# A change to a kernel

A Trainium2 kernel in Tile for eight cores. Each change is traced through the code before it is run; then its result is given, and at the end why.

## The inputs

From the reference program:

~~~python
D_MODEL = 1024
BATCH = 1
SEQ = 512
DEPTH = 2
CHUNK = 64
EPS = 1e-6
ATT_HEAD_DIM = 64
ATT_Q_HEADS = 8
ATT_KV_HEADS = 2
ATT_GROUP = ATT_Q_HEADS // ATT_KV_HEADS
WINDOW = 128
SGU_BLOCK = 128
SGU_GROUPS = 8
SGU_GROUP_DIM = 64
SGU_WIDTH = SGU_GROUPS * SGU_GROUP_DIM
Q_W = ATT_Q_HEADS * ATT_HEAD_DIM
KV_W = ATT_KV_HEADS * ATT_HEAD_DIM
IN_W = Q_W + 2 * KV_W + 2 * SGU_WIDTH
MIX_W = Q_W + SGU_WIDTH
D_FF = 4 * D_MODEL
kernel_name = "hybrid_swa_sink_alibi_gmlp_block"
_drawn_inputs = setup_float32
def setup_float32(seed: int = 0) -> dict:
    key = jax.random.key(0)
    ks = jax.random.split(key, 12)
    f32 = jnp.float32
    x = jax.random.normal(ks[0], (BATCH, SEQ, D_MODEL), f32)
    norm_mix = 1.0 + 0.05 * jax.random.normal(ks[1], (DEPTH, D_MODEL), f32)
    w_in = jax.random.normal(ks[2], (DEPTH, D_MODEL, IN_W), f32) * D_MODEL ** -0.5
    sinks = 0.5 * jax.random.normal(ks[3], (DEPTH, ATT_Q_HEADS), f32)
    w_s = jax.random.normal(ks[4], (DEPTH, SGU_GROUPS, SGU_BLOCK, SGU_BLOCK), f32) * SGU_BLOCK ** -0.5
    b_s = 1.0 + 0.1 * jax.random.normal(ks[5], (DEPTH, SGU_GROUPS, SGU_BLOCK), f32)
    w_o = jax.random.normal(ks[6], (DEPTH, MIX_W, D_MODEL), f32) * MIX_W ** -0.5
    norm_ffn = 1.0 + 0.05 * jax.random.normal(ks[7], (DEPTH, D_MODEL), f32)
    w_up = jax.random.normal(ks[8], (DEPTH, D_MODEL, D_FF), f32) * D_MODEL ** -0.5
    w_down = jax.random.normal(ks[9], (DEPTH, D_FF, D_MODEL), f32) * D_FF ** -0.5
    norm_final = 1.0 + 0.05 * jax.random.normal(ks[10], (D_MODEL,), f32)
    return {"x": x, "norm_mix": norm_mix, "w_in": w_in, "sinks": sinks,
            "w_s": w_s, "b_s": b_s, "w_o": w_o, "norm_ffn": norm_ffn,
            "w_up": w_up, "w_down": w_down, "norm_final": norm_final}
def setup_float32(seed=0):
    import zlib
    import numpy as np
    out = dict(_drawn_inputs(seed))
    spreads = {}
    factors = {'sinks': 6.901}
    for name, (base, spread) in spreads.items():
        noise = np.random.default_rng([zlib.crc32(name.encode()), seed]).standard_normal(out[name].shape)
        drawn = base * np.exp(spread * noise) if base else spread * noise
        out[name] = __import__('jax').numpy.asarray(drawn.astype(out[name].dtype))
    for name, factor in factors.items():
        out[name] = (out[name] * factor).astype(out[name].dtype)
    return out
def setup_inputs():
    return {k: jnp.asarray(v).astype(jnp.bfloat16) for k, v in setup_float32(0).items()}
~~~

## The kernel

This version passes the check below.

~~~python
import numpy as np
import ml_dtypes
import concourse.bass as bass
from concourse import mybir
BF = mybir.dt.bfloat16
F32 = mybir.dt.float32
ALU = mybir.AluOpType
ACTF = mybir.ActivationFunctionType
AX = mybir.AxisListType
C8 = ("core_a", "core_b", "hbm")
NG = 4
F = 72
FS = 65
EPS = 1e-6
GC = 0.7978845608028654
def input_shard_spec():
    return {
        "x": (None, None, C8),
        "norm_mix": (None, C8),
        "norm_ffn": (None, C8),
        "norm_final": (C8,),
        "sinks": (None, C8),
        "w_s": (None, C8, None, None),
        "b_s": (None, C8, None),
        "w_o": (None, None, C8),
        "w_up": (None, None, C8),
        "w_down": (None, C8, None),
    }
def _bias_table():
    q = np.arange(64)[:, None]
    k = np.arange(128)[None, :]
    dist = np.abs(q + 64 - k).astype(np.float32)
    both = np.concatenate([np.concatenate([dist[:, 64:], dist[:, :64]], 1), dist], 0)
    tab = np.zeros((8, 128, 2, 128), np.float32)
    for h in range(8):
        b = -8.0 * (2.0 ** -(h + 1)) * both
        tab[h, :, 0] = b
        first = b.copy()
        first[0:64, 64:128] = -1e31
        tab[h, :, 1] = first
    return tab.reshape(8, 128, 256).astype(ml_dtypes.bfloat16)
class Bank:
    def __init__(self, dt):
        self.dt, self.t, self.idx = dt, None, None
class Op:
    __slots__ = ("fifo", "i", "durs", "fn", "r", "w", "alloc", "free", "g", "bias", "preds", "succs", "prio", "start",
                 "end", "eng", "after", "dma", "inst", "name", "ready")
class Graph:
    def __init__(self):
        self.ops, self.writers = [], {}
    def op(self, name, durs, fn, r=(), w=(), alloc=None, free=(), g=0, after=0.0, dma=0.0, fifo=False):
        o = Op()
        o.fifo = fifo
        durs = DUR.get(name, durs)
        o.i, o.name, o.durs, o.fn, o.r, o.w = len(self.ops), name, durs, fn, list(r), list(w)
        o.alloc, o.free, o.g, o.after, o.dma = alloc, list(free), g, after, dma
        o.inst, o.succs = None, []
        for k in o.w:
            self.writers.setdefault(k, []).append(o)
        self.ops.append(o)
        return o
    def link(self):
        for o in self.ops:
            o.preds = []
            for k in o.r:
                for p in self.writers[k]:
                    if p is not o:
                        o.preds.append(p)
                        p.succs.append(o)
    def schedule(self, stagger, weights):
        for o in reversed(self.ops):
            d = min(o.durs.values()) + (o.dma + 0.9 if o.dma else 0.15)
            o.prio = d + max((s.prio for s in o.succs), default=0.0)
        for o in self.ops:
            o.bias = o.prio - stagger * o.g + weights.get(o.name, 0.0) if o.name not in FIXED else FIXED[o.name]
        free = {"PE": 0.0, "ACT": 0.0, "DVE": 0.0, "POOL": 0.0, "SP": 0.0}
        dma_free, lanes = 0.0, []
        queue = [o for o in self.ops if o.fifo]
        head = {o.i: n for n, o in enumerate(queue)}
        nq = 0
        banks = [0.0] * 8
        missing = {o.i: len(o.preds) for o in self.ops}
        ready, order = [], []
        def arrive(o):
            o.ready = {}
            for e in o.durs:
                t = o.after
                for p in o.preds:
                    hop = 0.02 if p.dma else (0.06 if p.eng == e else (0.2 if p.eng == "PE" else 0.13))
                    t = max(t, p.end + hop)
                o.ready[e] = t
            ready.append(o)
        for o in self.ops:
            if not o.preds:
                arrive(o)
        while ready:
            best = None
            bank_t = min(banks)
            cand = []
            for o in ready:
                e_best = None
                if o.fifo and head[o.i] != nq:
                    continue
                for e, d in o.durs.items():
                    s = max(free[e], o.ready[e])
                    if o.alloc is not None:
                        s = max(s, bank_t)
                    if o.dma and e != "POOL" and len(lanes) >= 8:
                        s = max(s, lanes[-8])
                    if e_best is None or s + d < e_best[0]:
                        e_best = (s + d, s, e)
                cand.append((e_best[1], e_best[2], o))
            lo = min(c[0] for c in cand)
            best = max((c for c in cand if c[0] <= lo + 1e-9), key=lambda c: c[2].bias)
            s, e, o = best
            ready.remove(o)
            o.start, o.eng = s, e
            o.end = s + o.durs[e]
            free[e] = o.end
            if o.alloc is not None:
                b = max((i for i in range(8) if banks[i] <= s + 1e-9), key=lambda i: banks[i])
                o.alloc.idx = b
                banks[b] = 1e9
            for f in o.free:
                banks[f.idx] = o.end + 0.15
            if o.dma:
                ds = max(o.end + (0.45 if e == "POOL" else 0.65), dma_free)
                dma_free = ds + o.dma
                o.end = dma_free + (0.3 if e == "POOL" else 0.95)
                if e != "POOL":
                    lanes.append(o.end)
                if o.fifo:
                    nq += 1
            order.append(o)
            for q in o.succs:
                missing[q.i] -= 1
                if missing[q.i] == 0:
                    arrive(q)
        assert len(order) == len(self.ops)
        order.sort(key=lambda o: (o.start, o.i))
        return max(o.end for o in self.ops), order
DUR = {
    'add': {'DVE': 0.202},
    'bna': {'DVE': 0.075},
    'bns': {'DVE': 0.135},
    'dg': {'DVE': 0.163},
    'dnev': {'ACT': 0.478, 'DVE': 0.6},
    'evA': {'ACT': 0.304, 'DVE': 0.325},
    'evB': {'DVE': 0.258},
    'exp': {'ACT': 0.387},
    'fcp': {'DVE': 0.131, 'ACT': 0.16},
    'gate': {'DVE': 0.196},
    'gel': {'DVE': 0.202},
    'gin': {'DVE': 0.202},
    'hsq': {'ACT': 0.307, 'DVE': 0.202},
    'mev': {'DVE': 0.131, 'ACT': 0.16},
    'npay': {'DVE': 0.196, 'ACT': 0.293},
    'nsq': {'ACT': 0.2, 'DVE': 0.202},
    'osc': {'ACT': 0.198, 'DVE': 0.192},
    'ptev': {'ACT': 0.158, 'DVE': 0.131},
    'qkev': {'ACT': 0.264, 'DVE': 0.198},
    'rbev': {'ACT': 0.158, 'DVE': 0.198},
    'rl': {'DVE': 0.075},
    'rz': {'DVE': 0.335},
    'smax': {'DVE': 0.263},
    'st': {'DVE': 0.077},
    'tanh': {'ACT': 0.2},
    'usq': {'ACT': 0.251},
    'vn': {'DVE': 0.223},
    'vw': {'ACT': 0.147, 'DVE': 0.085, 'POOL': 0.176},
    'wst': {'DVE': 0.25},
    'x0': {'ACT': 0.158, 'DVE': 0.198},
    'trqk': {'PE': 0.14},
    'sc': {'PE': 0.16},
    'trp': {'PE': 0.07},
    'trm': {'PE': 0.07},
    'pv': {'PE': 0.1},
    'nst': {'PE': 0.04},
    'up': {'PE': 1.07},
    'dn': {'PE': 1.07},
    'inA': {'PE': 0.79},
    'inB': {'PE': 0.54},
    'wo': {'PE': 0.54},
    'sum': {'PE': 0.54},
}
FIXED = {"warm": -1e6, "lda": 1e3, "table": 500.0}
STAGGER = 1.0
WEIGHTS = {}
def kernel(tc, ins, outs):
    build(tc, ins, outs)
def build(tc, ins, outs):
    nc = tc.nc
    out = outs[0]
    G = Graph()
    SYNC = mybir.DependencyInfo(mybir.DependencyClass.Sync, mybir.DependencyReason.DATA)
    ET = mybir.EngineType
    import contextlib
    with contextlib.ExitStack() as es:
        kp = es.enter_context(tc.sbuf_pool(name="keep", bufs=1))
        pp = es.enter_context(tc.psum_pool(name="ps", bufs=1))
        def keep(shape, dt, name):
            return kp.tile(shape, dt, name=name, tag=name)
        def lazy(shape, dt, name, tag=None):
            box = []
            def get():
                if not box:
                    box.append(kp.tile(shape, dt, name=name, tag=tag or name))
                return box[0]
            return get
        def engine(o):
            return {"ACT": nc.scalar, "DVE": nc.vector, "POOL": nc.gpsimd, "PE": nc.tensor, "SP": nc.sync}[o.eng]
        XG = {(l, g): keep([128, 8, F], F32, f"xg{l}{g}") for l in range(3) for g in range(NG)}
        XF = {(l, g): keep([128, 8, F], F32, f"xf{l}{g}") for l in range(2) for g in range(NG)}
        MG = {(l, g): keep([128, 8, 128], BF, f"mg{l}{g}") for l in range(2) for g in range(NG)}
        RV = {(l, g): keep([128, 8, 128], BF, f"rv{l}{g}") for l in range(2) for g in range(NG)}
        W_IN = [keep([128, 8, 320], BF, f"win{l}") for l in range(2)]
        W_O = [keep([128, 8, 128], BF, f"wo{l}") for l in range(2)]
        W_UP = [keep([128, 8, 512], BF, f"wup{l}") for l in range(2)]
        W_DN = [keep([128, 4, 1024], BF, f"wdn{l}") for l in range(2)]
        xin = keep([128, NG, 128], BF, "xin")
        gm = keep([128, 2], BF, "gm")
        gf = keep([128, 2], BF, "gf")
        gl = keep([128, 1], BF, "gl")
        bias = keep([128, 2, 128], BF, "bias")
        sink = keep([128, 2], BF, "sink")
        wsl = keep([128, 2, 128], BF, "wsl")
        bsb = keep([128, 2], BF, "bsb")
        ident = keep([128, 128], BF, "ident")
        ones = keep([128, 128], BF, "ones")
        zeroT = keep([64, 64], BF, "zeroT")
        mhalf = keep([128, 1], F32, "mhalf")
        gm32 = keep([128, 2], F32, "gm32")
        gf32 = keep([128, 2], F32, "gf32")
        gl32 = keep([128, 1], F32, "gl32")
        bs32 = keep([128, 2], F32, "bs32")
        sk32 = keep([128, 2], F32, "sk32")
        WST = keep([128, 2, 128], BF, "wst")
        TSC = {(l, g): keep([128, 129], F32, f"tsc{l}{g}") for l in range(2) for g in range(NG)}
        btab = nc.inline_tensor(_bias_table(), name="alibi_bias")
        cc_box, sems, gates = [], [], []
        def PE(name, dur, fn, **kw):
            return G.op(name, {"PE": dur}, lambda o: fn(), **kw)
        def load(name, dma, dst, src, key, after=0.0, eng="SP"):
            def run(o):
                to, frm = dst, src
                if callable(src):
                    to, frm = src()
                    to = dst if to is None else to
                d = engine(o).dma_start(out=to, in_=frm)
                done = [q for q in gates if q.end <= o.start]
                if after > 0 and done:
                    gate = max(done, key=lambda q: q.end)
                    tc.add_manual_dep(d.ins, gate.inst.ins.name, SYNC, reason="load order")
                return d
            return G.op(name, {eng: {"ldp": 1.41, "ldd": 0.46}.get(name, 0.38)}, run, w=[key], after=after, dma=dma, fifo=eng == "SP")
        def send(name, dst, src_fn, key_in, key_out, g, cols=None, a2a=False):
            def run(o):
                cc, s = cc_box[0], sems.pop()
                if a2a:
                    inc = cc.remote_dma_broadcast_einops(dst[:], src_fn()[:], remote_sem=s, rearrange="R p S f -> S p R f")
                else:
                    d = dst[:] if cols is None else dst[:, :, 0:cols]
                    inc = cc.remote_dma_broadcast_einops(d, src_fn()[:], remote_sem=s, repeat="R p f -> S p R f")
                cc.wait_inc(s, inc, acquire=[dst[:]])
            return G.op(name, {"POOL": 0.06}, run, r=key_in, w=[key_out], g=g, dma=0.74)
        def win_segment(l, i, eng):
            pid = get_pid(eng)
            kvh = pid // 4
            src = ins["w_in"][l].rearrange("(k p) n -> p k n", p=128)
            off = (pid * 64, kvh * 64 + 512, kvh * 64 + 640, pid * 64 + 768, pid * 64 + 1280)[i]
            return W_IN[l][:, :, i * 64:(i + 1) * 64], src[:, :, bass.ds(off, 64)]
        def win_key(l, i):
            return ("winA", l) if i < 3 else ("winB", l)
        load("ld", 0.74, xin[:], ins["x"][0].rearrange("(n p) d -> p n d", p=128), "xin")
        pids = {}
        def get_pid(eng):
            if eng not in pids:
                pids[eng] = (nc.scalar if eng == "ACT" else nc.sync).partition_id()
            return pids[eng]
        load("lda", 0.11, gm[:], ins["norm_mix"].rearrange("l d -> d l"), "gm", eng="ACT")
        load("lda", 0.06, sink[:], ins["sinks"].rearrange("l o -> o l").to_broadcast([128, 2]), "sink", eng="ACT")
        G.op("table", {"ACT": 1.28}, lambda o: None, after=0.01)
        for i in range(5):
            load("ldp" if i == 0 else "ldd", 0.73, None, lambda i=i: win_segment(0, i, "SP"), win_key(0, i))
        load("ldd", 0.18, bias[:].rearrange("p a b -> p (a b)"),
             lambda: (None, btab[bass.ds(get_pid("SP"), 1)].rearrange("a p f -> p (a f)")), "bias")
        for name, dma, dst, src in (("wsl", 0.37, wsl, ins["w_s"].rearrange("l o i j -> i (l o) j")),
                                    ("bsb", 0.11, bsb, ins["b_s"].rearrange("l o i -> i (l o)")),
                                    ("gf", 0.11, gf, ins["norm_ffn"].rearrange("l d -> d l"))):
            load("ld", dma, dst[:], src, name, 4.5)
        def load_wo(l, after):
            for half in range(2):
                load("ld", 0.74, W_O[l][half * 64:(half + 1) * 64],
                     ins["w_o"][l][half * 512:(half + 1) * 512, :].rearrange("(k p) n -> p k n", p=64), ("wo", l),
                     after + half * 1.4 if after else 0.0)
        def load_wup(l, after, step=1.4):
            src = ins["w_up"][l].rearrange("(k p) n -> p k n", p=128)
            for i in range(4):
                load("ld", 0.77, W_UP[l][:, i * 2:i * 2 + 2], src[:, i * 2:i * 2 + 2], ("wup", l), after + step * i)
        def load_wdn(l, after, step=1.4):
            src = ins["w_down"][l].rearrange("(k p) n -> p k n", p=128)
            for i in range(4):
                load("ld", 0.77, W_DN[l][:, i], src[:, i], ("wdn", l), after + step * i)
        load_wo(0, 7.0)
        load_wup(0, 9.0, 1.0)
        load_wdn(0, 13.0, 1.2)
        load("ld", 0.06, gl[:], ins["norm_final"].rearrange("(d o) -> d o", o=1), "gl", 17.5)
        t = 18.0
        for i in range(5):
            load("ldp" if i == 0 else "ldd", 0.73, None, lambda i=i: win_segment(1, i, "SP"), win_key(1, i), t)
            t += 1.4
        load_wo(1, t)
        load_wup(1, t + 3)
        load_wdn(1, t + 9)
        def c_ident(o):
            nc.gpsimd.memset(ident[:], 0.0)
            return nc.gpsimd.affine_select(out=ident[:], in_=ident[:], compare_op=ALU.not_equal, fill=1.0, base=0,
                                           pattern=[[-1, 128]], channel_multiplier=1)
        G.op("c", {"POOL": 0.6}, c_ident, w=["ident"])
        def c_const(o):
            nc.vector.memset(ones[:], 1.0)
            nc.vector.memset(zeroT[:], 0.0)
            nc.vector.memset(mhalf[:], -0.5)
            for l in range(2):
                nc.vector.memset(WST[64:128, l, 0:64], 0.0)
        G.op("c", {"DVE": 0.6}, c_const, w=["ones", "zeroT", "mhalf", "wst_z"])
        wb = Bank(F32)
        def warm():
            for i in range(4):
                j = nc.tensor.matmul(wb.t[:, 0:128], lhsT=ones[:], rhs=ones[:], start=True, stop=True)
            return j
        for i in range(14):
            PE("warm", 0.43, warm, r=["ones"], w=["warm"], alloc=wb if i == 0 else None, free=[wb] if i == 13 else [])
        def castop(dst, src, kin, kout, after=0.0):
            G.op("cast", {"DVE": 0.07}, lambda o: nc.vector.tensor_copy(dst, src), r=[kin], w=[kout], after=after)
        castop(gm32[:], gm[:], "gm", "gm32")
        castop(gf32[:], gf[:], "gf", "gf32", 12.0)
        castop(gl32[:], gl[:], "gl", "gl32", 26.0)
        G.op("cast", {"DVE": 0.07}, lambda o: nc.vector.tensor_scalar(
            out=bs32[:], in0=bsb[:], scalar1=0.5, scalar2=None, op0=ALU.mult), r=["bsb"], w=["bs32"], after=11.5)
        def c_sink(o):
            nc.vector.tensor_scalar(out=sk32[:], in0=sink[:], scalar1=-1.0, scalar2=None, op0=ALU.mult)
            for l in range(2):
                for g in range(NG):
                    nc.vector.tensor_copy(TSC[l, g][:, 128:129], sk32[:, l:l + 1])
        G.op("c", {"DVE": 0.8}, c_sink, r=["sink"], w=["sk32"])
        for l in range(2):
            b = Bank(BF)
            PE("tr", 0.1, lambda b=b, l=l: nc.tensor.transpose(b.t[:, 0:128], wsl[:, l, :], ident[:]),
               r=["wsl", "ident"], w=[("wsp", l)], alloc=b, after=10.8)
            def wsc(o, b=b, l=l):
                nc.vector.tensor_scalar(out=WST[0:64, l, :], in0=b.t[0:64, 0:128], scalar1=0.5, scalar2=None, op0=ALU.mult)
                return nc.vector.tensor_scalar(out=WST[64:128, l, 64:128], in0=b.t[64:128, 64:128], scalar1=0.5,
                                               scalar2=None, op0=ALU.mult)
            G.op("wst", {"DVE": 0.3}, wsc, r=[("wsp", l), "wst_z"], w=[("wst", l)], free=[b])
        X = {}
        def pow_op(name, src, src_key, out_key, tag, g):
            r = lazy([128, 1], F32, tag)
            G.op(name, {"POOL": 0.51}, lambda o: nc.gpsimd.tensor_tensor(out=r()[:], in0=src()[:], in1=mhalf[:], op=ALU.pow),
                 r=[src_key, "mhalf"], w=[out_key], g=g)
            return r
        def mean_sq(tag, buf, key, g):
            st = lazy([128, 1], F32, tag)
            G.op("st", {"DVE": 0.08}, lambda o: nc.vector.tensor_reduce(
                out=st()[:], in_=buf[:, :, 64:65].rearrange("p r o -> p (r o)"), axis=AX.X, op=ALU.add),
                r=[key], w=[("st", tag)], g=g)
            return st
        def norm_send(x, xkey, gain, gkey, dst, okey, g, tag, final=False):
            sq = lazy([128, 128], BF, f"sq{tag}", f"sq{g}")
            pay = lazy([128, FS], F32, f"pay{tag}")
            b = Bank(F32)
            G.op("nsq", {"ACT": 0.21}, lambda o: nc.scalar.activation(sq()[:], x()[:], ACTF.Square)
                 if o.eng == "ACT" else nc.vector.tensor_tensor(out=sq()[:], in0=x()[:], in1=x()[:], op=ALU.mult),
                 r=[xkey], w=[("sq", tag)], g=g)
            PE("nst", 0.06, lambda: nc.tensor.matmul(b.t[:, 0:1], lhsT=sq()[:], rhs=ones[:, 0:1], start=True, stop=True),
               r=[("sq", tag), "ones"], w=[("sps", tag)], alloc=b, g=g)
            G.op("nstat", {"DVE": 0.07}, lambda o: nc.vector.tensor_scalar(
                out=pay()[:, 64:65], in0=b.t[:, 0:1], scalar1=1.0 / 1024, scalar2=EPS / 8, op0=ALU.mult, op1=ALU.add),
                r=[("sps", tag)], w=[("pay", tag)], free=[b], g=g)
            def scaled(o, dst_ap):
                if o.eng == "DVE":
                    return nc.vector.tensor_scalar(out=dst_ap, in0=x()[:], scalar1=gain, scalar2=None, op0=ALU.mult)
                return nc.scalar.activation(dst_ap, x()[:], ACTF.Copy, scale=gain)
            if not final:
                G.op("npay", {"DVE": 0.2, "ACT": 0.3}, lambda o: scaled(o, pay()[:, 0:64].bitcast(BF)),
                     r=[xkey, gkey], w=[("pay", tag)], g=g)
            else:
                xb = lazy([128, 128], BF, f"xb{tag}")
                b2 = Bank(BF)
                G.op("npay", {"DVE": 0.2, "ACT": 0.3}, lambda o: scaled(o, xb()[:]), r=[xkey, gkey], w=[("xb", tag)], g=g)
                PE("tr", 0.09, lambda: nc.tensor.transpose(b2.t[:, 0:128], xb()[:], ident[:]),
                   r=[("xb", tag)], w=[("xbt", tag)], alloc=b2, g=g)
                G.op("fcp", {"DVE": 0.14, "ACT": 0.2}, lambda o: copy(o, pay()[:, 0:64].bitcast(BF), b2.t[:, 0:128]),
                     r=[("xbt", tag)], w=[("pay", tag)], free=[b2], g=g)
            send("sx", dst, pay, [("pay", tag)], okey, g, cols=FS)
        def copy(o, dst, src):
            if o.eng == "ACT":
                return nc.scalar.copy(dst, src)
            return (nc.gpsimd if o.eng == "POOL" else nc.vector).tensor_copy(dst, src)
        for g in range(NG):
            b2 = Bank(BF)
            PE("tr", 0.09, lambda b2=b2, g=g: nc.tensor.transpose(b2.t[:, 0:128], xin[:, g, :], ident[:]),
               r=["xin", "ident"], w=[("x0p", g)], alloc=b2, g=g)
            x0 = lazy([128, 128], F32, f"x0_{g}")
            G.op("x0", {"DVE": 0.16, "ACT": 0.2}, lambda o, b2=b2, x0=x0: copy(o, x0()[:], b2.t[:, 0:128]),
                 r=[("x0p", g)], w=[("x", 0, g)], free=[b2], g=g)
            X[g] = (x0, ("x", 0, g))
            norm_send(x0, ("x", 0, g), gm32[:, 0:1], "gm32", XG[0, g], ("xg", 0, g), g, f"i{g}")
        QKV, QKT = {}, {}
        def s0(l, g):
            T = f"{l}{g}"
            st = mean_sq(f"stg{T}", XG[l, g], ("xg", l, g), g)
            r = pow_op("pow", st, ("st", f"stg{T}"), ("r", l, g), f"r{T}", g)
            xk = lambda k: XG[l, g][:, k, 0:64].bitcast(BF)
            ba, bb = Bank(F32), Bank(F32)
            def proj(b, c0, n):
                for k in range(8):
                    i = nc.tensor.matmul(b.t[:, 0:n], lhsT=xk(k), rhs=W_IN[l][:, k, c0:c0 + n], start=(k == 0), stop=(k == 7))
                return i
            PE("inA", 0.78, lambda: proj(ba, 0, 192), r=[("xg", l, g), ("winA", l)], w=[("qkvp", l, g)], alloc=ba, g=g)
            PE("inB", 0.52, lambda: proj(bb, 192, 128), r=[("xg", l, g), ("winB", l)], w=[("uvp", l, g)], alloc=bb, g=g)
            qkv = lazy([128, 192], BF, f"qkv{T}")
            QKV[l, g] = qkv
            def ev(o):
                if o.eng == "ACT":
                    return nc.scalar.activation(qkv()[:], ba.t[:, 0:192], ACTF.Copy, scale=r()[:])
                return nc.vector.tensor_scalar(out=qkv()[:], in0=ba.t[:, 0:192], scalar1=r()[:], scalar2=None, op0=ALU.mult)
            G.op("evA", {"ACT": 0.33, "DVE": 0.28}, ev, r=[("qkvp", l, g), ("r", l, g)], w=[("qkv", l, g)], free=[ba], g=g)
            uv = lazy([128, 128], F32, f"uv{T}", f"uv{g}")
            usq = lazy([128, 128], F32, f"usq{T}", f"usq{g}")
            G.op("evB", {"DVE": 0.2}, lambda o: nc.vector.tensor_scalar(
                out=uv()[:], in0=bb.t[:, 0:128], scalar1=r()[:], scalar2=None, op0=ALU.mult),
                r=[("uvp", l, g), ("r", l, g)], w=[("uv", l, g)], g=g)
            G.op("usq", {"ACT": 0.3}, lambda o: nc.scalar.activation(usq()[:], bb.t[:, 0:128], ACTF.Square, scale=r()[:]),
                 r=[("uv", l, g)], w=[("usq", l, g)], free=[bb], g=g)
            bt = Bank(BF)
            def tqk():
                nc.tensor.transpose(bt.t[0:64, 0:128], qkv()[:, 0:64], ident[:])
                return nc.tensor.transpose(bt.t[0:64, 128:256], qkv()[:, 64:128], ident[:])
            PE("trqk", 0.16, tqk, r=[("qkv", l, g), "ident"], w=[("qkp", l, g)], alloc=bt, g=g)
            qk = lazy([64, 256], BF, f"qk{T}")
            QKT[l, g] = qk
            G.op("qkev", {"DVE": 0.26, "ACT": 0.3}, lambda o: copy(o, qk()[:], bt.t[0:64, 0:256]),
                 r=[("qkp", l, g)], w=[("qk", l, g)], free=[bt], g=g)
            bsx = Bank(F32)
            def scores():
                prev = zeroT[:] if g == 0 else QKT[l, g - 1]()[:, 192:256]
                nc.tensor.matmul(bsx.t[0:64, 0:64], lhsT=qk()[:, 0:64], rhs=qk()[:, 128:192], start=True, stop=True)
                nc.tensor.matmul(bsx.t[0:64, 64:128], lhsT=qk()[:, 0:64], rhs=prev, start=True, stop=True)
                return nc.tensor.matmul(bsx.t[64:128, 0:128], lhsT=qk()[:, 64:128], rhs=qk()[:, 128:256], start=True, stop=True)
            PE("sc", 0.15, scores, r=[("qk", l, g), "zeroT"] + ([("qk", l, g - 1)] if g else []), w=[("scp", l, g)], alloc=bsx, g=g)
            t_ = TSC[l, g]
            nm = lazy([128, 1], F32, f"nm{T}")
            G.op("smax", {"DVE": 0.21}, lambda o: nc.vector.tensor_tensor_reduce(
                out=t_[:, 0:128], in0=bsx.t[:, 0:128], in1=bias[:, 1 if g == 0 else 0, :], scale=-0.125,
                scalar=sk32[:, l:l + 1], op0=ALU.add, op1=ALU.min, accum_out=nm()[:]),
                r=[("scp", l, g), "bias", "sk32"], w=[("t", l, g)], free=[bsx], g=g)
            p = lazy([128, 129], BF, f"p{T}", f"p{g}")
            ls = lazy([128, 1], F32, f"ls{T}")
            rl = lazy([128, 1], F32, f"rl{T}")
            G.op("exp", {"ACT": 0.38}, lambda o: nc.scalar.activation(
                p()[:], t_[:], ACTF.Exp, bias=nm()[:], scale=-1.0, accum_out=ls()[:]),
                r=[("t", l, g)], w=[("p", l, g)], g=g)
            G.op("rl", {"DVE": 0.07}, lambda o: nc.vector.reciprocal(rl()[:], ls()[:]), r=[("p", l, g)], w=[("rl", l, g)], g=g)
            bp = Bank(BF)
            PE("trp", 0.09, lambda: nc.tensor.transpose(bp.t[:, 0:128], p()[:, 0:128], ident[:]),
               r=[("p", l, g)], w=[("ptp", l, g)], alloc=bp, g=g)
            pT = lazy([128, 128], BF, f"pT{T}", f"pT{g}")
            G.op("ptev", {"DVE": 0.15, "ACT": 0.2}, lambda o: copy(o, pT()[:], bp.t[:, 0:128]),
                 r=[("ptp", l, g)], w=[("pT", l, g)], free=[bp], g=g)
            bo = Bank(F32)
            vkeys = []
            if g:
                vw = lazy([128, 64], BF, f"vw{T}", f"vw{g}")
                for lo, src, k in ((0, qkv, ("qkv", l, g)), (64, QKV[l, g - 1], ("qkv", l, g - 1))):
                    G.op("vw", {"POOL": 0.18, "DVE": 0.11, "ACT": 0.16}, lambda o, lo=lo, src=src: copy(
                        o, vw()[lo:lo + 64, :], src()[lo:lo + 64, 128:192]), r=[k], w=[("vw", l, g)], g=g)
                vkeys = [("vw", l, g)]
            def pv():
                n, v0 = (128, vw()[:]) if g else (64, qkv()[0:64, 128:192])
                nc.tensor.matmul(bo.t[0:64, 0:64], lhsT=pT()[0:n, 0:64], rhs=v0, start=True, stop=True)
                return nc.tensor.matmul(bo.t[64:128, 0:64], lhsT=pT()[:, 64:128], rhs=qkv()[:, 128:192], start=True, stop=True)
            PE("pv", 0.12, pv, r=[("pT", l, g)] + vkeys, w=[("op", l, g)], alloc=bo, g=g)
            mx = lazy([128, 128], BF, f"mx{T}", f"mx{g}")
            def sc_o(o):
                if o.eng == "DVE":
                    return nc.vector.tensor_scalar(out=mx()[:, 0:64], in0=bo.t[:, 0:64], scalar1=rl()[:], scalar2=None, op0=ALU.mult)
                return nc.scalar.activation(mx()[:, 0:64], bo.t[:, 0:64], ACTF.Copy, scale=rl()[:])
            G.op("osc", {"DVE": 0.14, "ACT": 0.25}, sc_o, r=[("op", l, g), ("rl", l, g)], w=[("mx", l, g)], free=[bo], g=g)
            G.op("gin", {"DVE": 0.2}, lambda o: nc.vector.scalar_tensor_tensor(
                out=usq()[:], in0=usq()[:], scalar=1.0 / 0.044715, in1=uv()[:], op0=ALU.add, op1=ALU.mult),
                r=[("usq", l, g)], w=[("gin", l, g)], g=g)
            th = lazy([128, 128], F32, f"th{T}", f"th{g}")
            G.op("tanh", {"ACT": 0.2}, lambda o: nc.scalar.activation(th()[:], usq()[:], ACTF.Tanh, scale=GC * 0.044715),
                 r=[("gin", l, g)], w=[("th", l, g)], g=g)
            g2 = lazy([128, 128], F32, f"g2{T}", f"g2{g}")
            G.op("gel", {"DVE": 0.2}, lambda o: nc.vector.scalar_tensor_tensor(
                out=g2()[:], in0=th()[:], scalar=1.0, in1=uv()[:], op0=ALU.add, op1=ALU.mult),
                r=[("th", l, g)], w=[("g2", l, g)], g=g)
            bst = lazy([128, 6], F32, f"bst{T}")
            mv = lazy([128, 2], F32, f"mv{T}")
            ve = lazy([128, 1], F32, f"ve{T}")
            G.op("bns", {"DVE": 0.14}, lambda o: nc.vector.bn_stats(bst()[:], g2()[:, 64:128]), r=[("g2", l, g)], w=[("bst", l, g)], g=g)
            G.op("bna", {"DVE": 0.08}, lambda o: nc.vector.bn_aggr(mv()[:], bst()[:]), r=[("bst", l, g)], w=[("mv", l, g)], g=g)
            G.op("ve", {"DVE": 0.07}, lambda o: nc.vector.tensor_scalar(
                out=ve()[:], in0=mv()[:, 1:2], scalar1=4 * EPS, scalar2=None, op0=ALU.add), r=[("mv", l, g)], w=[("ve", l, g)], g=g)
            rs = pow_op("pow", ve, ("ve", l, g), ("rs", l, g), f"rs{T}", g)
            vn = lazy([128, 64], BF, f"vn{T}", f"vn{g}")
            G.op("vn", {"DVE": 0.14}, lambda o: nc.vector.tensor_scalar(
                out=vn()[:], in0=g2()[:, 64:128], scalar1=mv()[:, 0:1], scalar2=rs()[:], op0=ALU.subtract, op1=ALU.mult),
                r=[("rs", l, g)], w=[("vn", l, g)], g=g)
            bg = Bank(F32)
            PE("gmm", 0.05, lambda: nc.tensor.matmul(bg.t[:, 0:64], lhsT=WST[:, l, :], rhs=vn()[:], start=True, stop=True),
               r=[("vn", l, g), ("wst", l)], w=[("gp", l, g)], alloc=bg, g=g)
            G.op("gate", {"DVE": 0.14}, lambda o: nc.vector.scalar_tensor_tensor(
                out=mx()[:, 64:128], in0=bg.t[:, 0:64], scalar=bs32[:, l:l + 1], in1=g2()[:, 0:64], op0=ALU.add, op1=ALU.mult),
                r=[("gp", l, g), "bs32"], w=[("mx", l, g)], free=[bg], g=g)
            bm = Bank(BF)
            PE("trm", 0.09, lambda: nc.tensor.transpose(bm.t[:, 0:128], mx()[:], ident[:]),
               r=[("mx", l, g)], w=[("mp", l, g)], alloc=bm, g=g)
            mpay = lazy([128, 128], BF, f"mpay{T}")
            G.op("mev", {"DVE": 0.15, "ACT": 0.2}, lambda o: copy(o, mpay()[:], bm.t[:, 0:128]),
                 r=[("mp", l, g)], w=[("mpay", l, g)], free=[bm], g=g)
            send("sm", MG[l, g], mpay, [("mpay", l, g)], ("mg", l, g), g)
        def s1(l, g):
            b = Bank(F32)
            def mm():
                for k in range(8):
                    i = nc.tensor.matmul(b.t[:, 0:128], lhsT=W_O[l][:, k, :], rhs=MG[l, g][:, k, :], start=(k == 0), stop=(k == 7))
                return i
            PE("wo", 0.52, mm, r=[("mg", l, g), ("wo", l)], w=[("wop", l, g)], alloc=b, g=g)
            x, xkey = X[g]
            x1 = lazy([128, 128], F32, f"x1_{l}{g}")
            k1 = ("x1", l, g)
            G.op("add", {"DVE": 0.2}, lambda o: nc.vector.tensor_tensor(out=x1()[:], in0=b.t[:, 0:128], in1=x()[:], op=ALU.add),
                 r=[("wop", l, g), xkey], w=[k1], free=[b], g=g)
            X[g] = (x1, k1)
            norm_send(x1, k1, gf32[:, l:l + 1], "gf32", XF[l, g], ("xf", l, g), g, f"f{l}{g}")
        def s2(l, g):
            T = f"{l}{g}"
            xf = XF[l, g]
            st = mean_sq(f"stf{T}", xf, ("xf", l, g), g)
            r = pow_op("pow", st, ("st", f"stf{T}"), ("rf", l, g), f"rf{T}", g)
            dg = lazy([128, 128], BF, f"dg{T}", f"dg{g}")
            G.op("dg", {"DVE": 0.14}, lambda o: nc.vector.tensor_scalar(
                out=dg()[:], in0=ident[:], scalar1=r()[:], scalar2=None, op0=ALU.mult), r=[("rf", l, g)], w=[("dg", l, g)], g=g)
            br = Bank(F32)
            PE("rb", 0.07, lambda: nc.tensor.matmul(br.t[:, 0:128], lhsT=ones[:], rhs=dg()[:], start=True, stop=True),
               r=[("dg", l, g), "ones"], w=[("rbp", l, g)], alloc=br, g=g)
            rb = lazy([128, 128], F32, f"rb{T}", f"rb{g}")
            G.op("rbev", {"ACT": 0.2, "DVE": 0.2}, lambda o: copy(o, rb()[:], br.t[:, 0:128]),
                 r=[("rbp", l, g)], w=[("rb", l, g)], free=[br], g=g)
            h = lazy([128, 4, 128], BF, f"h{T}", f"h{g}")
            for pr in range(2):
                b = Bank(F32)
                def up(pr=pr, b=b):
                    for f in range(2):
                        for k in range(8):
                            c = (pr * 2 + f) * 128
                            i = nc.tensor.matmul(b.t[:, f * 128:(f + 1) * 128], lhsT=W_UP[l][:, k, c:c + 128],
                                                 rhs=xf[:, k, 0:64].bitcast(BF), start=(k == 0), stop=(k == 7))
                    return i
                PE("up", 1.04, up, r=[("xf", l, g), ("wup", l)], w=[("upp", l, g, pr)], alloc=b, g=g)
                rz = lazy([128, 2, 128], BF, f"rz{T}{pr}", f"rz{g}{pr}")
                G.op("rz", {"DVE": 0.34}, lambda o, b=b, rz=rz: nc.vector.scalar_tensor_tensor(
                    out=rz()[:], in0=b.t[:, 0:256].rearrange("p (f t) -> p f t", f=2), scalar=0.0,
                    in1=rb()[:].unsqueeze(1).to_broadcast([128, 2, 128]), op0=ALU.max, op1=ALU.mult),
                    r=[("upp", l, g, pr), ("rb", l, g)], w=[("rz", l, g, pr)], free=[b], g=g)
                def sqr(o, pr=pr, rz=rz):
                    if o.eng == "ACT":
                        return nc.scalar.activation(h()[:, pr * 2:pr * 2 + 2, :], rz()[:], ACTF.Square)
                    return nc.vector.tensor_tensor(out=h()[:, pr * 2:pr * 2 + 2, :], in0=rz()[:], in1=rz()[:], op=ALU.mult)
                G.op("hsq", {"ACT": 0.31, "DVE": 0.21}, sqr, r=[("rz", l, g, pr)], w=[("h", l, g)], g=g)
            snd = lazy([128, 8, 128], BF, f"snd{T}", f"snd{g}")
            for half in range(2):
                b = Bank(F32)
                def down(half=half, b=b):
                    for d in range(4):
                        for f in range(4):
                            c = (half * 4 + d) * 128
                            i = nc.tensor.matmul(b.t[:, d * 128:(d + 1) * 128], lhsT=W_DN[l][:, f, c:c + 128],
                                                 rhs=h()[:, f, :], start=(f == 0), stop=(f == 3))
                    return i
                PE("dn", 1.04, down, r=[("h", l, g), ("wdn", l)], w=[("dnp", l, g, half)], alloc=b, g=g)
                G.op("dnev", {"ACT": 0.55, "DVE": 0.6}, lambda o, half=half, b=b: copy(
                    o, snd()[:, half * 4:half * 4 + 4, :].rearrange("p a b -> p (a b)"), b.t[:]),
                    r=[("dnp", l, g, half)], w=[("snd", l, g)], free=[b], g=g)
            send("sr", RV[l, g], snd, [("snd", l, g)], ("rv", l, g), g, a2a=True)
        def s3(l, g):
            b = Bank(F32)
            def mm():
                for k in range(8):
                    i = nc.tensor.matmul(b.t[:, 0:128], lhsT=ident[:], rhs=RV[l, g][:, k, :], start=(k == 0), stop=(k == 7))
                return i
            PE("sum", 0.52, mm, r=[("rv", l, g)], w=[("sump", l, g)], alloc=b, g=g)
            x, xkey = X[g]
            x2 = lazy([128, 128], F32, f"x2_{l}{g}")
            k2 = ("x2", l, g)
            G.op("add", {"DVE": 0.2}, lambda o: nc.vector.tensor_tensor(out=x2()[:], in0=b.t[:, 0:128], in1=x()[:], op=ALU.add),
                 r=[("sump", l, g), xkey], w=[k2], free=[b], g=g)
            X[g] = (x2, k2)
            if l == 0:
                norm_send(x2, k2, gm32[:, 1:2], "gm32", XG[1, g], ("xg", 1, g), g, f"g{l}{g}")
            else:
                norm_send(x2, k2, gl32[:, 0:1], "gl32", XG[2, g], ("xg", 2, g), g, f"g{l}{g}", final=True)
        def s4(g):
            xg = XG[2, g]
            st = mean_sq(f"sto{g}", xg, ("xg", 2, g), g)
            r = pow_op("pow", st, ("st", f"sto{g}"), ("ro", g), f"ro{g}", g)
            ob = lazy([128, 8, 128], BF, f"o{g}", f"snd{g}")
            for h0, h1, durs in ((0, 6, {"DVE": 0.4}), (6, 8, {"ACT": 0.34})):
                def fin(o, h0=h0, h1=h1):
                    src = xg[:, h0:h1, 0:64].bitcast(BF)
                    if o.eng == "ACT":
                        return nc.scalar.activation(ob()[:, h0:h1, :], src, ACTF.Copy, scale=r()[:])
                    return nc.vector.tensor_scalar(out=ob()[:, h0:h1, :], in0=src, scalar1=r()[:], scalar2=None, op0=ALU.mult)
                G.op("fin", durs, fin, r=[("ro", g)], w=[("o", g)], g=g)
            G.op("st_out", {"SP": 0.38}, lambda o: nc.sync.dma_start(
                out=out[0, g * 128:(g + 1) * 128, :], in_=ob()[:].rearrange("p a b -> p (a b)")),
                r=[("o", g)], w=[("out", g)], g=g, dma=0.74)
        for l in range(2):
            for s in (s0, s1, s2, s3):
                for g in range(NG):
                    s(l, g)
        for g in range(NG):
            s4(g)
        G.link()
        span, order = G.schedule(STAGGER, WEIGHTS)
        print("model makespan", span)
        es.enter_context(tc.manual_schedule(engines={ET.PE, ET.Activation, ET.DVE, ET.Pool, ET.SP}))
        cc = es.enter_context(tc.collective(replica_groups=[list(range(8))], sems=36,
                                            shared_outs=[t[:] for d in (XG, XF, MG, RV) for t in d.values()]))
        cc_box.append(cc)
        sems.extend(cc.sems)
        for o in order:
            if o.alloc is not None:
                a = o.alloc
                a.t = pp.tile([128, 512] if a.dt == F32 else [128, 1024], a.dt, name=f"ps{a.idx}", tag=f"ps{a.idx}")
            o.inst = o.fn(o)
            if o.eng in ("PE", "ACT", "DVE") and not o.dma and o.inst is not None:
                gates.append(o)
~~~

## The check

Each version is built for the chip and then run in the instruction-level simulator with its race detector on. The run must end, and the outputs must be finite and agree with the reference within bounds. A version can fail by a data race, a semaphore race, a deadlock, NaN or inf, wrong values, a read of memory that it has not written, or a refusal by the build. The simulator fills memory that was never written with NaN and refuses most reads of bytes that still belong to an earlier tile. Tile gives a tile its slot at its first write; tiles of one tag take their slots in the order in which the code first writes them, while other ready work may be reordered; a deadlock over slots is found when the kernel is built. The race detector takes semaphore waits and drains, with what follows from them, as order. Queue order serves between TensorE's matmuls and transposes, except in the row-tile case below; on another engine it does not order a compute instruction's write after an earlier compute instruction's read, whatever the distance. It also counts as data races, when nothing orders them, two engines on one PSUM bank and 32-partition quadrant, reads included; two matmuls from different row tiles of one tiling mode into one bank and quadrant; and two Pool instructions in which different Q7 cores both read or both write the same 16 partitions, the cores being counted from each operand's start partition. A wait on an engine's compute instruction covers its earlier compute instructions. Most reads of SBUF or PSUM bytes last written under another tensor's name are refused, padding included.

## Change 1, to the kernel above

~~~diff
--- before.py
+++ after.py
@@ -43,14 +43,14 @@
     def __init__(self, dt):
         self.dt, self.t, self.idx = dt, None, None
 class Op:
-    __slots__ = ("fifo", "i", "durs", "fn", "r", "w", "alloc", "free", "g", "bias", "preds", "succs", "prio", "start",
+    __slots__ = ("fifo", "sk", "dur", "i", "durs", "fn", "r", "w", "alloc", "free", "g", "bias", "preds", "succs", "prio", "start",
                  "end", "eng", "after", "dma", "inst", "name", "ready")
 class Graph:
     def __init__(self):
-        self.ops, self.writers = [], {}
+        self.ops, self.writers, self.stage = [], {}, "init"
     def op(self, name, durs, fn, r=(), w=(), alloc=None, free=(), g=0, after=0.0, dma=0.0, fifo=False):
         o = Op()
-        o.fifo = fifo
+        o.fifo, o.sk = fifo, self.stage
         durs = DUR.get(name, durs)
         o.i, o.name, o.durs, o.fn, o.r, o.w = len(self.ops), name, durs, fn, list(r), list(w)
         o.alloc, o.free, o.g, o.after, o.dma = alloc, list(free), g, after, dma
@@ -67,12 +67,27 @@
                     if p is not o:
                         o.preds.append(p)
                         p.succs.append(o)
-    def schedule(self, stagger, weights):
+    def priorities(self):
         for o in reversed(self.ops):
             d = min(o.durs.values()) + (o.dma + 0.9 if o.dma else 0.15)
             o.prio = d + max((s.prio for s in o.succs), default=0.0)
+    def schedule(self, plan):
+        stages, kinds = plan
         for o in self.ops:
-            o.bias = o.prio - stagger * o.g + weights.get(o.name, 0.0) if o.name not in FIXED else FIXED[o.name]
+            o.bias = FIXED[o.name] if o.name in FIXED else o.prio + stages.get(o.sk, 0.0) + kinds.get(o.name, 0.0)
+        ticks = {}
+        def pe_clock(t):
+            n = int((t + PHASE) / TICK)
+            if ticks.get(n - 1, 0.0) < 3060:
+                return 1.625
+            return 1.0 if ticks.get(n - 2, 0.0) >= 3060 else 0.8125
+        def pe_count(t, dur, cols):
+            end = t + dur
+            while t < end - 1e-9:
+                n = int((t + PHASE) / TICK + 1e-9)
+                e = min(end, (n + 1) * TICK - PHASE)
+                ticks[n] = ticks.get(n, 0.0) + cols * (e - t) / dur
+                t = e
         free = {"PE": 0.0, "ACT": 0.0, "DVE": 0.0, "POOL": 0.0, "SP": 0.0}
         dma_free, lanes = 0.0, []
         queue = [o for o in self.ops if o.fifo]
@@ -115,7 +130,12 @@
             s, e, o = best
             ready.remove(o)
             o.start, o.eng = s, e
-            o.end = s + o.durs[e]
+            o.dur = o.durs[e]
+            if e == "PE":
+                cols = 1950 * o.dur
+                o.dur *= pe_clock(s)
+                pe_count(s, o.dur, cols)
+            o.end = s + o.dur
             free[e] = o.end
             if o.alloc is not None:
                 b = max((i for i in range(8) if banks[i] <= s + 1e-9), key=lambda i: banks[i])
@@ -183,9 +203,9 @@
     'wo': {'PE': 0.54},
     'sum': {'PE': 0.54},
 }
+PHASE, TICK = 8.72, 3.4133
 FIXED = {"warm": -1e6, "lda": 1e3, "table": 500.0}
-STAGGER = 1.0
-WEIGHTS = {}
+PLAN = ({}, {})
 def kernel(tc, ins, outs):
     build(tc, ins, outs)
 def build(tc, ins, outs):
@@ -621,11 +641,14 @@
         for l in range(2):
             for s in (s0, s1, s2, s3):
                 for g in range(NG):
+                    G.stage = f"{l}{g}{s.__name__}"
                     s(l, g)
         for g in range(NG):
+            G.stage = f"o{g}"
             s4(g)
         G.link()
-        span, order = G.schedule(STAGGER, WEIGHTS)
+        G.priorities()
+        span, order = G.schedule(PLAN)
         print("model makespan", span)
         es.enter_context(tc.manual_schedule(engines={ET.PE, ET.Activation, ET.DVE, ET.Pool, ET.SP}))
         cc = es.enter_context(tc.collective(replica_groups=[list(range(8))], sems=36,
~~~

### Trace

1. The hunks, in order.
 - `Op.__slots__` gains `sk` and `dur`. No memory is touched.
 - `Graph.__init__` gains `self.stage = "init"`, and `op` stores `o.sk`.
 - `priorities()` takes over the longest-path loop. `schedule(plan)` builds `bias` from `prio` plus two dictionaries, and `- stagger * o.g` disappears. `pe_clock` and `pe_count` are added.
 - The pick sets `o.dur`, stretched on PE by 1.0, 0.8125 or 1.625, and then `o.end`.
 - `PHASE, TICK` are added, `PLAN = ({}, {})` replaces `STAGGER` and `WEIGHTS`, and `G.stage` is set in the loops.
 - No shape, tag, semaphore count or operand changes. Among what moves are the order of `order`, and with it the PSUM index `a.idx` of each bank, the engine `o.eng` of ops that list several, and the emission order.

2. Are the new names sound Python? `ticks`, `PHASE` and `TICK` are defined before `schedule` runs. `pe_count` advances to `(n + 1) * TICK - PHASE` per trip; at t = 0.8, n = int(9.52/3.4133) = 2 and the next edge is 1.52, so it progresses. `o.start`, `o.eng` and `o.end` are still set. `plan` unpacks into two dictionaries. This closes.

3. Do the 36 semaphores still suffice? Sends: `norm_send` 4 + 8 + 8 = 20, `sm` 8, `sr` 8, in all 36. This matches `sems=36`, each popped once whatever the order.

4. Can an SBUF tag with one slot be reused too early under a new order? `sq{g}`: its reader `nst` leads to `nstat`, `pay` and the send, and the group's next `nsq` descends from that send. `uv`, `usq`, `th` and `g2` end in `gate`, which precedes `trm` and `sm`; the layer 1 tile descends from these. `p`, `pT` and `vw` end in `pv`, `osc`, `mx`. `dg`, `rb` and `rz` end in `hsq`; `h` ends in `dn`; `snd` ends in `sr`, before `ob` of tag `snd{g}`. Each reuse but that of `vw` descends from the last reader by graph edges, so any topological order is safe for those tags; the layer 1 `vw` copy that reads `qkv` of g-1 does not descend from layer 0's `pv` of g, and rests on the order chosen.

5. Could `warm` number 1 run before the one that takes the bank? All become ready when `c_const` ends, in op order, while all 8 banks are at 0.0. `max` returns the first of equals, so number 0 goes first and number 13 last.

6. PSUM banks: does every holder get freed without needing another bank? `ba` is freed by `evA`, which needs `r` from POOL, no bank. `bb` is freed by `usq`, behind `evB`, no bank. `bo` needs `rl`, no bank. The `dn` bank is freed by `dnev` directly. The `up` bank is different: it is freed by `rz`, whose reads are `r=[("upp", l, g, pr), ("rb", l, g)]`. `("rb", l, g)` comes through `rbev` from `PE("rb", ..., alloc=br)`, which must take a bank itself. Four groups times two `pr` make exactly 8 `up` banks, and there are 8 banks.

7. Question: which is picked when `up` and `rb` are both ready? Let P be the priority of `rz`.
 - `up`: 1.07 + 0.15 + P = 1.22 + P.
 - `rbev`: 0.158 + 0.15 + P; `rb`: 0.07 + 0.15 more, so 0.528 + P.
 P is the same in all four groups of a layer: the cross-group edge through `scores` leads from `qk` of g into `sc` of g and `sc` of g+1, with equal tails, and the `vw` edge is shorter.
 Before, with stagger 1.0, `up` of group 1 scored 0.22 + P, below `rb` of group 0 at 0.528 + P, so `rb` of group 0 ran before group 1's first `up`. Now `up` of every group scores 1.22 + P and beats `rb` of group 0.

8. Do the `up` ops really come back to back? Without stagger the bias favours upstream work, so groups advance nearly together. `wup` of layer 0 is issued from 9 to 12, landing near 12 + 0.38 + 0.65 + 0.77 + 0.95 = 14.75. The first `sx` sends queue behind 3.65 of `win` loads plus `bias`, so `xg` arrives near 7.5 and later, about 0.74 apart. The `s0` tail, `sm`, `wo` and the second `sx` put `xf` of group 0 near 17 to 18, after the weights. Later groups follow by roughly 0.8 to 1.3, an estimate.

9. First trip: `xf` of group 0 lands, and its two `up` ops take at least 2.14, or 3.48 at factor 1.625. Group 0's `rb` becomes ready after `st` 0.077, `pow` 0.51, `dg` 0.163 and hops, about 1.1, during the first `up`. When PE frees, both start times equal `free["PE"]`, and the second `up` wins. By its end `xf` of group 1 has arrived, so its `up` wins. Middle trip: groups 1 and 2 occupy banks 3 to 6. `wo` and `nst` of late groups outrank `up`, but their banks free through `add` and `nstat`. Last trip: 7 banks are at 1e9, one is free; group 3's last `up` and `rb` have the same start, and `up` takes the eighth.

10. What then? `bank_t = min(banks)` is 1e9. Each `rb` has s = 1e9; no `rz` can run. Once everything else is exhausted, `rb` is picked at s = 1e9, and `banks[i] <= s + 1e9`-style protection does not hold: the test `banks[i] <= s + 1e-9` accepts an occupied bank. The assertion on `len(order)` still passes.

11. Correction to step 10: the test is only `banks[i] <= s + 1e-9`; 1e9 <= 1e9 is true, so the conclusion stands.

12. Emission: `pp.tile(..., tag=f"ps{a.idx}")` with `bufs=1` gives the `rb` output a slot still held by an `up` tile. The `up` tile is released after `rz`; `rz` reads `rb()`, written by `rbev` after this `rb` matmul. `rb` waits for `rz` and `rz` for `rb`: a cycle over a slot, found at build.

13. What could avert it? A PE gap between ready `up` ops of different groups, after `rb` becomes ready. Two `up` ops cover 2.14 to 3.48 per group, more than the estimated arrival spacing, and the new clock factor only lengthens them. Layer 1 repeats the danger with its own eight.

14. Remaining places: bank release times still use `o.end + 0.15` from stretched ends, so ordinary reuse sorts after its freeing op. `gates` compares `q.end <= o.start`, which points only to earlier ops, so load edges do not go backwards.

15. Weighing: the semaphores and new helpers close, and the tags likely do. The one open fault is the eight `up` banks with `rb` outranked once the stagger is gone. It depends on arrival times estimated by hand, but the ranking 1.22 against 0.528 is exact and the timing favours it. The forecast is a slot deadlock at build.

Verdict before the run: it deadlocks (chance of passing: 27 in 100).

### Result

The version deadlocked.

~~~text
concourse.bass_interp.DeadlockException: Deadlock detected!
Tile ps0_911 (needed by I-912, InstMatmult from kernel.py::568) is waiting for a slot of tag 'ps0' (without tag= or offset=, a tile's tag is its name) of pool 'ps' (bufs=1); all of that tag's slots are held by ps0_746.
If the tiles on a line above must be live at the same time, raise bufs= for their tag or give some of them another tag.
Core 0, ins I-914, InstMatmult from kernel.py::568 deadlocked waiting for instruction I-912, InstMatmult from kernel.py::568 to start in instruction I-914
Core 0, ins I-916, InstMatmult from kernel.py::568 deadlocked waiting for instruction I-914, InstMatmult from kernel.py::568 to start in instruction I-916
Core 0, ins I-918, InstTensorCopy from kernel.py::418 deadlocked waiting for instruction I-912, InstMatmult from kernel.py::568 to complete in instruction I-918
Core 0, ins I-922, InstTensorCopy from kernel.py::419 deadlocked waiting for instruction I-914, InstMatmult from kernel.py::568 to complete in instruction I-922
Core 0, ins I-922, InstTensorCopy from kernel.py::419 deadlocked waiting for instruction I-912, InstMatmult from kernel.py::568 to start in instruction I-922
Core 0, ins I-924, InstTensorCopy from kernel.py::418 deadlocked waiting for instruction I-916, InstMatmult from kernel.py::568 to complete in instruction I-924
Core 0, ins I-924, InstTensorCopy from kernel.py::418 deadlocked waiting for instruction I-918, InstTensorCopy from kernel.py::418 to start in instruction I-924
Core 0, ins I-926, InstTensorScalarPtr from kernel.py::585 deadlocked waiting for instruction I-918, InstTensorCopy from /opt
~~~

## Trying a fix

Steps 6, 7 and 12 found it: line 568 is the `rb` matmul; I-912 needs `ps0_911`, while `ps0_746`, likely an `up` tile, awaits `rz` (line 585). The message is cut at I-926. Each second `up` must follow its group's `rb`, capping blocked `up` banks at four.

~~~diff
--- before.py
+++ after.py
@@ -581,5 +581,6 @@
                                                  rhs=xf[:, k, 0:64].bitcast(BF), start=(k == 0), stop=(k == 7))
                     return i
-                PE("up", 1.04, up, r=[("xf", l, g), ("wup", l)], w=[("upp", l, g, pr)], alloc=b, g=g)
+                PE("up", 1.04, up, r=[("xf", l, g), ("wup", l)] + ([("rbp", l, g)] if pr else []),
+                   w=[("upp", l, g, pr)], alloc=b, g=g)
                 rz = lazy([128, 2, 128], BF, f"rz{T}{pr}", f"rz{g}{pr}")
                 G.op("rz", {"DVE": 0.34}, lambda o, b=b, rz=rz: nc.vector.scalar_tensor_tensor(
~~~

Before a group's `rb` has run, only its `pr` 0 bank can wait for it, so four groups block at most four of eight banks and `rb` always finds one. The new edge runs from an earlier op to a later one, so the graph stays acyclic and `priorities()` stays valid. It also lifts `rb` above that `up`. No tile or semaphore is added. The remaining risk is a second fault in the new order that the deadlock hid. Chance of passing: 88 in 100.

The patched version passed the check.

The run confirms that holding each second `up` behind its group's `rb` cures the slot deadlock; it was not run on a chip. It does not show that "must follow" is right: a ranking that lets `rb` win in time would also do. Given up is some freedom to start the second `up` before `rb`; the dropped stagger and the clock model stay. The test `banks[i] <= s + 1e-9` could still be guarded against 1e9.

## Why change 1 failed

The message gives the deciding rule: with bufs=1, one `ps` tag has one slot. A matmul whose output must be evacuated before `rz` can free banks cannot itself wait for one of those banks.

Before the change, `- stagger * o.g` protected these lines: it put group 1's `up` at 0.22, below group 0's `rb` at 0.528. The 1e9 entries in `banks` gave no protection.

On a chip. The build stops while the instructions are being ordered, so no program exists and nothing reaches a chip.

The trace in hindsight. Step 7 decided it, with step 6: eight `up` banks, and `rb` outranked once the stagger is gone.

Step 9, "at least 2.14": `pe_clock` can return 0.8125, so two `up` ops can take 1.74. Step 13, "only lengthens them": that same factor shortens them.

Step 9, "during the first `up`": with the hops, `rb` is ready about 1.16 after `xf` lands, while the first `up` ends at 1.09 at factor 1.0 and 0.89 at 0.8125. If PE is idle when `xf` lands, the second `up` then starts unopposed, and the step is right only at 1.625 (1.76); if PE is busy and the first `up` starts later, `rb` can still become ready during it.

Steps 8, 9 and 13 rested on estimated arrivals; the first run shows that the banks did fill, but not those times or the layer, and its message names only one held tile, so that all eight holders were `up` tiles is inferred. Step 2 has `ticks` defined before `schedule` runs; it is made inside `schedule`, ahead of its first use, so nothing hangs on it. Step 11 left step 10's conclusion standing, correctly. For the second danger in step 13, layer 1, the patched version has the same edge, since `s2` builds both layers.

To carry over. When a change removes or alters the priorities of a list scheduler that hands out PSUM banks, look for an op that holds a bank until a result which itself needs a bank, and count whether such holders can fill all 8 before that op is picked.
